# A change to a kernel

A Trainium2 kernel in Tile. Each change is traced through the code before it is run; then its result is given, and at the end why.

## The inputs

From the reference program:

~~~python
D_MODEL = 1024
BATCH = 1
SEQ = 512
DEPTH = 1
CHUNK = 64
Q_BLOCK = 128
HEAD_DIM = 64
N_HEADS_DSA = 8
N_HEADS_SB = 8
IDX_HEADS = 8
IDX_DIM = 64
TOPK_MAX = 256
N_REL_BUCKETS = 32
REL_MAX_DIST = 128
D_FF = 2816
CONV_WIDTH = 3
LN_EPS = 1e-5
DEEPNORM_ALPHA = (2.0 * DEPTH) ** 0.25
DEEPNORM_BETA = (8.0 * DEPTH) ** -0.25
WIDTH_DSA = N_HEADS_DSA * HEAD_DIM
WIDTH_SB = N_HEADS_SB * HEAD_DIM
IN_SIZES = (WIDTH_DSA, WIDTH_DSA, WIDTH_DSA, IDX_HEADS * IDX_DIM, IDX_DIM, IDX_HEADS,
            WIDTH_SB, WIDTH_SB, WIDTH_SB, D_MODEL, D_MODEL)
N_IN = sum(IN_SIZES)
IN_OFFSETS = tuple(int(o) for o in np.cumsum(IN_SIZES)[:-1])
kernel_name = 'hybrid_dsa_stickbreak_convffn_deepnorm'
_drawn_inputs = setup_inputs
def setup_inputs(seed: int = 0) -> dict:
    key = jax.random.key(seed)
    ks = jax.random.split(key, 16)
    f32 = jnp.float32
    nrm = lambda k, shape, scale: jax.random.normal(k, shape, f32) * scale
    return {
        'x': nrm(ks[0], (BATCH, SEQ, D_MODEL), 1.0),
        'rel_bias': nrm(ks[1], (N_REL_BUCKETS, N_HEADS_DSA), 0.5),
        'w_in': nrm(ks[2], (DEPTH, D_MODEL, N_IN), D_MODEL ** -0.5),
        'b_gates': nrm(ks[3], (DEPTH, 2, D_MODEL), 0.02),
        'w_branch_dsa': nrm(ks[4], (DEPTH, WIDTH_DSA, D_MODEL), WIDTH_DSA ** -0.5),
        'w_branch_sb': nrm(ks[5], (DEPTH, WIDTH_SB, D_MODEL), WIDTH_SB ** -0.5),
        'w_out': nrm(ks[6], (DEPTH, D_MODEL, D_MODEL), DEEPNORM_BETA * D_MODEL ** -0.5),
        'ln1_g': 1.0 + nrm(ks[7], (DEPTH, D_MODEL), 0.02),
        'ln1_b': nrm(ks[8], (DEPTH, D_MODEL), 0.02),
        'w_ffn_in': nrm(ks[9], (DEPTH, D_MODEL, 2 * D_FF), D_MODEL ** -0.5),
        'conv_w': nrm(ks[10], (DEPTH, CONV_WIDTH, D_FF), CONV_WIDTH ** -0.5),
        'conv_b': nrm(ks[11], (DEPTH, D_FF), 0.02),
        'w_ffn_out': nrm(ks[12], (DEPTH, D_FF, D_MODEL), DEEPNORM_BETA * D_FF ** -0.5),
        'ln2_g': 1.0 + nrm(ks[13], (DEPTH, D_MODEL), 0.02),
        'ln2_b': nrm(ks[14], (DEPTH, D_MODEL), 0.02),
    }
def setup_inputs(seed=0):
    import zlib
    import numpy as np
    out = dict(_drawn_inputs(seed))
    spreads = {}
    factors = {'rel_bias': 2.856,
     'b_gates': 33.916,
     'ln1_g': 2.73,
     'ln1_b': 2.835,
     'conv_b': 8.0,
     'ln2_g': 7.491,
     'ln2_b': 7.867}
    for name, (base, spread) in spreads.items():
        noise = np.random.default_rng([zlib.crc32(name.encode()), seed]).standard_normal(out[name].shape)
        drawn = base * np.exp(spread * noise) if base else spread * noise
        out[name] = __import__('jax').numpy.asarray(drawn.astype(out[name].dtype))
    for name, factor in factors.items():
        out[name] = (out[name] * factor).astype(out[name].dtype)
    return out
~~~

## The kernel

This version passes the check below.

~~~python
import math
from contextlib import ExitStack
import numpy as np
import concourse.bass as bass
import concourse.tile as tile
from concourse import mybir
from concourse.masks import make_identity
from concourse._compat import with_exitstack
F32 = mybir.dt.float32
F32R = mybir.dt.float32r
AF = mybir.ActivationFunctionType
ALU = mybir.AluOpType
PSUM = bass.MemoryType.PSUM
S = 512
D = 1024
DFF = 2816
H = 8
NB = 4
KC = D // 128
FC = DFF // 128
NREL = 640
ALPHA = 2.0 ** 0.25
EPS = 1e-5
NSEL = 128
BIG = 1.0e30
INVALID = -3.0e38
TAKEN = -3.3e38
OFF = {0: 0, 2: 128, 3: 512, 1: 1024}
ATT = 1280
def r32(ap):
    return ap.bitcast(F32)
class Stream:
    def __init__(self, nc, raw, ring, pieces, ahead_load, ahead_split):
        self.nc, self.raw, self.ring, self.pieces = nc, raw, ring, pieces
        self.al, self.asp = ahead_load, ahead_split
        self.loaded, self.split, self.used = {}, {}, 0
        self.nl = self.ns = 0
    def _advance(self, upto):
        nc = self.nc
        n = len(self.pieces)
        while self.nl < min(n, upto + self.al):
            key, src = self.pieces[self.nl]
            w = src.shape[-1]
            t = self.raw.tile([128, 1024], F32, tag="raw", name=f"raw_{self.nl}")
            nc.sync.dma_start(t[:, :w], src)
            self.loaded[self.nl] = (t, w)
            self.nl += 1
        while self.ns < min(n, upto + self.asp, self.nl):
            t, w = self.loaded.pop(self.ns)
            hi = self.ring.tile([128, 1024], F32R, tag="whi", name=f"whi_{self.ns}")
            lo = self.ring.tile([128, 1024], F32R, tag="wlo", name=f"wlo_{self.ns}")
            nc.scalar.activation(hi[:, :w], t[:, :w], AF.Copy)
            nc.vector.tensor_sub(lo[:, :w], t[:, :w], r32(hi[:, :w]))
            self.split[self.ns] = (hi, lo)
            self.ns += 1
    def get(self, key):
        i = self.used
        assert self.pieces[i][0] == key, (self.pieces[i][0], key)
        self._advance(i + 1)
        self.used += 1
        return self.split.pop(i)
@with_exitstack
def tile_block(ctx: ExitStack, tc: tile.TileContext, xT, xN, w_qi, w_ki, w_t, w_v, w_br, w_o, w_fi, w_fo,
               bg, cw, rel, onehot, lnp, out):
    nc = tc.nc
    def close(p):
        p.__exit__(None, None, None)
    def open_pool(name, side=None, **kw):
        c = tc.tile_pool(name=name, bufs=1, side=side, **kw)
        return c, c.__enter__()
    cst = ctx.enter_context(tc.tile_pool(name="cst", bufs=1))
    rawp = ctx.enter_context(tc.tile_pool(name="rawp", bufs=3))
    ring = ctx.enter_context(tc.tile_pool(name="ring", bufs=3))
    psA = ctx.enter_context(tc.tile_pool(name="psA", bufs=4, space=PSUM))
    psB = ctx.enter_context(tc.tile_pool(name="psB", bufs=4, space=PSUM))
    xc, xp = open_pool("xp", side="right")
    bc, bp = open_pool("bp")
    def pa(name):
        return psA.tile([128, 512], F32, tag="A", name=name)
    def pb(name):
        return psB.tile([128, 512], F32, tag="B", name=name)
    order = [(f"qi{k}", w_qi[k]) for k in range(KC)]
    order.append(("ki", w_ki))
    tchunk = [0]
    def add_t(key):
        order.append((key, w_t[tchunk[0]]))
        tchunk[0] += 1
    order += [(f"vs{g}", w_v[0, g]) for g in range(4)]
    add_t("qs0"), add_t("ks0")
    for p in range(4):
        if p < 3:
            add_t(f"qs{p+1}"), add_t(f"ks{p+1}")
        add_t(f"gb{2*p}"), add_t(f"gb{2*p+1}")
    add_t("qa0"), add_t("ka0")
    order += [(f"va{g}", w_v[1, g]) for g in range(4)]
    for p in range(4):
        order.append((f"bs{p}", w_br[1, p]))
        if p < 3:
            add_t(f"qa{p+1}"), add_t(f"ka{p+1}")
    for p in range(4):
        order.append((f"ba{p}", w_br[0, p]))
        add_t(f"ga{2*p}"), add_t(f"ga{2*p+1}")
    for f in range(FC):
        order.append((f"u{f}", w_fi[2 * f]))
        order.append((f"g{f}", w_fi[2 * f + 1]))
        if f >= 1 and f % 2 == 1:
            order.append((f"d0_{f//2}", w_fo[0, f // 2]))
    order += [(f"d1a_{i}", w_fo[1, i]) for i in range(FC // 2)]
    order += [(f"d1b_{i}", w_fo[1, i]) for i in range(FC // 2)]
    st = Stream(nc, rawp, ring, order, 3, 3)
    ident = cst.tile([128, 128], F32, name="ident")
    make_identity(nc, ident)
    first = cst.tile([128, 512], F32, name="first")
    nc.gpsimd.memset(first, 0.0)
    nc.gpsimd.affine_select(first, first, pattern=[[1, 512]], compare_op=ALU.not_equal, fill=1.0,
                            base=-383, channel_multiplier=-1)
    mhalf = cst.tile([128, 1], F32, name="mhalf")
    nc.gpsimd.memset(mhalf, -0.5)
    bgt = cst.tile([128, 16], F32, name="bgt")
    cwt = cst.tile([128, FC, 4], F32, name="cwt")
    xh, xl = [], []
    qps = [pa(f"qi_ps{n}") for n in range(4)]
    for k in range(KC):
        xr = bp.tile([128, 512], F32, tag="k", bufs=4, name=f"xr{k}")
        nc.sync.dma_start(xr, xT[k * 128:(k + 1) * 128, :])
        h = xp.tile([128, 512], F32R, tag="xh", bufs=KC, name=f"xh{k}")
        l = xp.tile([128, 512], F32R, tag="xl", bufs=KC, name=f"xl{k}")
        nc.scalar.activation(h, xr, AF.Copy)
        nc.vector.tensor_sub(l, xr, r32(h))
        xh.append(h)
        xl.append(l)
        wh, wl = st.get(f"qi{k}")
        for n in range(4):
            c = slice(n * 128, n * 128 + 128)
            nc.tensor.matmul(qps[n], wh[:, c], h, start=(k == 0), stop=False)
            nc.tensor.matmul(qps[n], wh[:, c], l, start=False, stop=False)
            nc.tensor.matmul(qps[n], wl[:, c], h, start=False, stop=(k == KC - 1))
    nc.gpsimd.dma_start(bgt, bg)
    nc.gpsimd.dma_start(cwt.rearrange("p a b -> p (a b)"), cw)
    oh = bp.tile([32, NREL], F32, tag="beta", bufs=2, name="oh")
    rb = cst.tile([32, H], F32, name="rb")
    nc.gpsimd.dma_start(oh, onehot)
    nc.gpsimd.dma_start(rb, rel)
    line = bp.tile([H, NREL], F32, tag="beta", bufs=2, name="line")
    for a, b in ((0, 512), (512, NREL)):
        ps = pb("line_ps")
        nc.tensor.matmul(ps[:H, :b - a], rb, oh[:, a:b], start=True, stop=True)
        nc.scalar.activation(line[:, a:b], ps[:H, :b - a], AF.Copy, scale=-1.0)
    s_line = nc.dram_tensor("s_line", (H, NREL), F32, kind="Internal").ap()
    s_win = nc.dram_tensor("s_win", (H, 128, 512), F32, kind="Internal").ap()
    nc.gpsimd.dma_start(s_line, line)
    nc.gpsimd.dma_start(s_win, bass.AP(tensor=s_line.tensor, offset=s_line.offset + 127,
                                       ap=[[NREL, H], [-1, 128], [1, 512]]))
    def proj_t(key, M=128):
        wh, wl = st.get(key)
        ps = pa(f"{key}_ps")
        for k in range(KC):
            c = slice(k * M, k * M + M)
            nc.tensor.matmul(ps[:M], wh[:, c], xh[k], start=(k == 0), stop=False)
            nc.tensor.matmul(ps[:M], wh[:, c], xl[k], start=False, stop=False)
            nc.tensor.matmul(ps[:M], wl[:, c], xh[k], start=False, stop=(k == KC - 1))
        return ps
    def stack_hl(ps, tag, bufs, name):
        a = bp.tile([128, 512], F32R, tag=tag, bufs=bufs, name=f"{name}a")
        b = bp.tile([128, 512], F32R, tag=tag, bufs=bufs, name=f"{name}b")
        nc.scalar.activation(a[0:64], ps[0:64], AF.Copy)
        nc.scalar.activation(b[64:128], ps[64:128], AF.Copy)
        nc.vector.tensor_sub(a[64:128], ps[0:64], r32(a[0:64]))
        nc.vector.tensor_sub(b[0:64], ps[64:128], r32(b[64:128]))
        return a, b
    def stack_dup(ps, scale, name):
        a = bp.tile([128, 2, 512], F32R, tag="q", bufs=4, name=f"{name}a")
        b = bp.tile([128, 2, 512], F32R, tag="q", bufs=4, name=f"{name}b")
        for t, own, oth in ((a, slice(0, 64), slice(64, 128)), (b, slice(64, 128), slice(0, 64))):
            nc.scalar.activation(t[own, 0], ps[own], AF.Copy, scale=scale)
            nc.vector.scalar_tensor_tensor(t[own, 1], ps[own], scale, r32(t[own, 0]), op0=ALU.mult, op1=ALU.subtract)
            nc.sync.dma_start(r32(t[oth]), r32(t[own]))
        return a, b
    def proj_v(which, name):
        pss = [pa(f"{name}_ps{i}") for i in range(NB)]
        for g in range(4):
            wh, wl = st.get(f"{which}{g}")
            for kk in range(2):
                k = 2 * g + kk
                c = slice(kk * 512, kk * 512 + 512)
                for i in range(NB):
                    r = slice(i * 128, i * 128 + 128)
                    nc.tensor.matmul(pss[i], xh[k][:, r], wh[:, c], start=(k == 0), stop=False)
                    nc.tensor.matmul(pss[i], xh[k][:, r], wl[:, c], start=False, stop=False)
                    nc.tensor.matmul(pss[i], xl[k][:, r], wh[:, c], start=False, stop=(k == KC - 1))
        vt = []
        for i in range(NB):
            v = bp.tile([128, H, 2, 64], F32R, tag="v", bufs=4, name=f"{name}{i}")
            src = pss[i].rearrange("p (h d) -> p h d", h=H)
            nc.scalar.activation(v[:, :, 0, :], src, AF.Copy)
            nc.vector.tensor_sub(v[:, :, 1, :], src, r32(v[:, :, 0, :]))
            vt.append(v)
        return vt
    qi = []
    for n in range(4):
        a = xp.tile([128, 512], F32R, tag="m", bufs=8, name=f"qi{n}a")
        b = xp.tile([128, 512], F32R, tag="m", bufs=8, name=f"qi{n}b")
        ps = qps[n]
        nc.scalar.activation(a[0:64], ps[0:64], AF.Copy)
        nc.scalar.activation(b[64:128], ps[64:128], AF.Copy)
        nc.vector.tensor_sub(a[64:128], ps[0:64], r32(a[0:64]))
        nc.vector.tensor_sub(b[0:64], ps[64:128], r32(b[64:128]))
        qi += [a, b]
    ps = proj_t("ki", M=72)
    kih = bp.tile([128, 512], F32R, tag="pt", bufs=8, name="kih")
    kil = bp.tile([128, 512], F32R, tag="pt", bufs=8, name="kil")
    wiT = bp.tile([8, 512], F32, tag="pt", bufs=8, name="wiT")
    nc.scalar.activation(wiT, ps[64:72], AF.Copy, scale=float(H) ** -0.5)
    for r in (slice(0, 64), slice(64, 128)):
        nc.scalar.activation(kih[r], ps[0:64], AF.Copy)
        nc.vector.tensor_sub(kil[r], ps[0:64], r32(kih[0:64]))
    wi = cst.tile([128, 3, H], F32, name="wi")
    ps = pb("wi_ps")
    for j in (1, 2, 3):
        nc.tensor.transpose(ps[:, (j - 1) * H:j * H], wiT[:, j * 128:j * 128 + 128], ident[:H, :H])
    nc.vector.tensor_copy(wi.rearrange("p a b -> p (a b)"), ps[:, :3 * H])
    score = {j: bp.tile([128, 128 * (j + 1)], F32, name=f"score{j}") for j in (1, 2, 3)}
    for h in range(H):
        for j in (1, 2, 3):
            N = 128 * (j + 1)
            ps = pb("dot_ps")
            r = slice(j * 128, j * 128 + 128)
            nc.tensor.matmul(ps[:, :N], qi[h][:, r], kih[:, :N], start=True, stop=False)
            nc.tensor.matmul(ps[:, :N], qi[h][:, r], kil[:, :N], start=False, stop=True)
            rl = bp.tile([128, 512], F32, tag="pt", bufs=8, name="relu")
            nc.scalar.activation(rl[:, :N], ps[:, :N], AF.Relu, scale=0.125)
            w = wi[:, j - 1, h:h + 1]
            if h == 0:
                nc.vector.tensor_scalar(score[j], rl[:, :N], w, None, op0=ALU.mult)
            else:
                nc.vector.scalar_tensor_tensor(score[j], rl[:, :N], w, score[j], op0=ALU.mult, op1=ALU.add)
    def select(j):
        N = 128 * (j + 1)
        sc = score[j]
        nc.gpsimd.memset(sc[0:64, N - 64:N], INVALID)
        for _ in range(NSEL // 8):
            m8 = bp.tile([128, 8], F32, tag="m8", bufs=2, name="m8")
            nc.vector.max(m8, sc)
            nc.vector.match_replace(sc, m8, sc, TAKEN)
        nc.vector.tensor_scalar(sc, sc, TAKEN, BIG, op0=ALU.not_equal, op1=ALU.mult)
    def attend(a, vt, h, ytmp):
        groups = (((0, 0),), ((1, 0), (3, 384)), ((2, 0),))
        pth, ptl = {}, {}
        for grp in groups:
            ps = pb("tr_ps")
            width = 0
            for i, o in grp:
                for j in range(i, NB):
                    c = OFF[j] + i * 128
                    nc.tensor.transpose(ps[:, o + (j - i) * 128:o + (j - i) * 128 + 128], a[:, c:c + 128], ident)
                width = max(width, o + 512 - 128 * i)
            th = bp.tile([128, 512], F32R, tag="pt", bufs=8, name="pth")
            tl = bp.tile([128, 512], F32R, tag="pt", bufs=8, name="ptl")
            nc.scalar.activation(th[:, :width], ps[:, :width], AF.Copy)
            nc.vector.tensor_sub(tl[:, :width], ps[:, :width], r32(th[:, :width]))
            for i, o in grp:
                pth[i] = th[:, o:o + 512 - 128 * i]
                ptl[i] = tl[:, o:o + 512 - 128 * i]
        ps = pb("av_ps")
        seq = [(i, t) for i in range(NB) for t in (pth, ptl)]
        for n, (i, t) in enumerate(seq):
            nc.tensor.matmul(ps[:, 128 * i:512], vt[i][:, h].rearrange("p a d -> p (a d)"), t[i],
                             start=(n == 0), stop=(n == len(seq) - 1))
        own = slice(64 * (h % 2), 64 * (h % 2) + 64)
        oth = slice(64 - 64 * (h % 2), 128 - 64 * (h % 2))
        tmp = bp.tile([128, 512], F32, tag="av", bufs=2, name="avt")
        nc.scalar.activation(tmp[own], ps[oth], AF.Copy)
        nc.vector.tensor_add(ytmp[own], ps[own], tmp[own])
    def finish_pair(ytmp, name):
        yh = xp.tile([128, 512], F32R, tag="y", bufs=10, name=f"{name}h")
        yl = xp.tile([128, 512], F32R, tag="y", bufs=10, name=f"{name}l")
        nc.scalar.activation(yh, ytmp, AF.Copy)
        nc.vector.tensor_sub(yl, ytmp, r32(yh))
        return yh, yl
    def sb_head(q, k, vt, h, ytmp):
        beta = bp.tile([128, ATT], F32, tag="beta", bufs=2, name="beta")
        keep = bp.tile([128, ATT + 1], F32, tag="keep", bufs=2, name="keep")
        nc.gpsimd.memset(keep[:, ATT:ATT + 1], 0.0)
        for grp in ((3,), (0, 2), (1,)):
            ps = pb("z_ps")
            o = 0
            for j in grp:
                N = 128 * (j + 1)
                for hl in range(2):
                    nc.tensor.matmul(ps[:, o:o + N], q[:, hl, j * 128:j * 128 + 128], k[:, :N],
                                     start=(hl == 0), stop=(hl == 1))
                o += N
            c = slice(OFF[grp[0]], OFF[grp[0]] + o)
            nc.scalar.activation(keep[:, c], ps[:, :o], AF.Sigmoid, scale=-0.125)
            nc.scalar.activation(beta[:, c], ps[:, :o], AF.Sigmoid, scale=0.125)
        for j in (0, 2, 3, 1):
            N = 128 * (j + 1)
            lo, hi = OFF[j], OFF[j] + N
            rev = keep[:, hi:lo:-1]
            nc.vector.tensor_tensor_scan(rev, rev, first[:, 512 - N:512][:, ::-1], 0.0, op0=ALU.mult, op1=ALU.max)
        nc.vector.tensor_mul(beta, beta, keep[:, 1:ATT + 1])
        attend(beta, vt, h, ytmp)
    def gate(key, col, pool, tag, bufs, name):
        ps = proj_t(key)
        g = pool.tile([128, 512], F32, tag=tag, bufs=bufs, name=name)
        nc.scalar.activation(g, ps, AF.Sigmoid, bias=bgt[:, col:col + 1])
        return g
    vt = proj_v("vs", "vs")
    qn = stack_dup(proj_t("qs0"), 1.0, "qs0")
    kn = stack_hl(proj_t("ks0"), "k", 4, "ks0")
    ys, m = [], []
    for p in range(4):
        q, k = qn, kn
        ytmp = bp.tile([128, 512], F32, tag="yt", bufs=2, name=f"yst{p}")
        sb_head(q[0], k[0], vt, 2 * p, ytmp)
        sb_head(q[1], k[1], vt, 2 * p + 1, ytmp)
        ys.append(finish_pair(ytmp, f"ys{p}"))
        if p < 3:
            qn = stack_dup(proj_t(f"qs{p+1}"), 1.0, f"qs{p+1}")
            kn = stack_hl(proj_t(f"ks{p+1}"), "k", 4, f"ks{p+1}")
        for n in (2 * p, 2 * p + 1):
            m.append(gate(f"gb{n}", 8 + n, xp, "m", 8, f"gb{n}"))
        if p < 3:
            select(p + 1)
    def dsa_head(q, k, vt, h, ytmp):
        win = bp.tile([128, 512], F32, tag="win", bufs=2, name="win")
        nc.gpsimd.dma_start(win, s_win[h])
        nc.gpsimd.memset(win[0:64, 448:512], BIG)
        bm = bp.tile([128, ATT + 1], F32, tag="keep", bufs=2, name="bm")
        for j in (1, 2, 3):
            N = 128 * (j + 1)
            nc.gpsimd.tensor_add(bm[:, OFF[j]:OFF[j] + N], win[:, 512 - N:512], score[j])
        lg = bp.tile([128, ATT], F32, tag="beta", bufs=2, name="lg")
        mn = bp.tile([128, NB], F32, tag="mn", bufs=2, name="mn")
        sm = bp.tile([128, NB], F32, tag="sm", bufs=2, name="sm")
        rs = bp.tile([128, NB], F32, tag="rs", bufs=2, name="rs")
        for grp in ((3,), (0, 2), (1,)):
            ps = pb("l_ps")
            o = 0
            for j in grp:
                N = 128 * (j + 1)
                for hl in range(2):
                    nc.tensor.matmul(ps[:, o:o + N], q[:, hl, j * 128:j * 128 + 128], k[:, :N],
                                     start=(hl == 0), stop=(hl == 1))
                c = slice(OFF[j], OFF[j] + N)
                b = win[:, 384:512] if j == 0 else bm[:, c]
                nc.vector.tensor_tensor_reduce(out=lg[:, c], in0=ps[:, o:o + N], in1=b, scale=1.0, scalar=3.0e38,
                                               op0=ALU.add, op1=ALU.min, accum_out=mn[:, j:j + 1])
                nc.scalar.activation(lg[:, c], lg[:, c], AF.Exp, scale=-1.0, bias=mn[:, j:j + 1],
                                     accum_out=sm[:, j:j + 1])
                o += N
        nc.vector.reciprocal(rs, sm)
        for j in range(NB):
            c = slice(OFF[j], OFF[j] + 128 * (j + 1))
            nc.vector.tensor_scalar(lg[:, c], lg[:, c], rs[:, j:j + 1], None, op0=ALU.mult)
        attend(lg, vt, h, ytmp)
    def branch(br, key, ys, p, use):
        wh, wl = st.get(f"{key}{p}")
        for nn in range(2):
            ps = pa(f"{key}_ps")
            for k in range(4):
                c = slice(nn * 512 + k * 128, nn * 512 + k * 128 + 128)
                nc.tensor.matmul(ps, wh[:, c], ys[k][0], start=(k == 0), stop=False)
                nc.tensor.matmul(ps, wh[:, c], ys[k][1], start=False, stop=False)
                nc.tensor.matmul(ps, wl[:, c], ys[k][0], start=False, stop=(k == 3))
            use(2 * p + nn, ps)
    def use_s(n, ps):
        nc.vector.tensor_mul(m[n], ps, m[n])
    qn = stack_dup(proj_t("qa0"), -0.125, "qa0")
    kn = stack_hl(proj_t("ka0"), "k", 4, "ka0")
    vt = proj_v("va", "va")
    ya = []
    for p in range(4):
        q, k = qn, kn
        ytmp = bp.tile([128, 512], F32, tag="yt", bufs=2, name=f"yat{p}")
        dsa_head(q[0], k[0], vt, 2 * p, ytmp)
        dsa_head(q[1], k[1], vt, 2 * p + 1, ytmp)
        branch(1, "bs", ys, p, use_s)
        ya.append(finish_pair(ytmp, f"ya{p}"))
        if p < 3:
            qn = stack_dup(proj_t(f"qa{p+1}"), -0.125, f"qa{p+1}")
            kn = stack_hl(proj_t(f"ka{p+1}"), "k", 4, f"ka{p+1}")
    close(bc)
    cc, cp = open_pool("cp", reuse_waits="tile")
    mh = [None] * 8
    ml = [None] * 8
    def use_a(n, ps):
        ga = cp.tile([128, 512], F32, tag="ga", bufs=2, name=f"ga{n}")
        nc.scalar.activation(ga, gps[n], AF.Sigmoid, bias=bgt[:, n:n + 1])
        nc.vector.tensor_mul(ga, ps, ga)
        nc.vector.tensor_add(ga, ga, m[n])
        mh[n] = cp.tile([128, 512], F32R, tag="mh", bufs=8, name=f"mh{n}")
        ml[n] = cp.tile([128, 512], F32R, tag="ml", bufs=8, name=f"ml{n}")
        nc.scalar.activation(mh[n], ga, AF.Copy)
        nc.vector.tensor_sub(ml[n], ga, r32(mh[n]))
    gps = {}
    for p in range(4):
        wh_wl = st.get(f"ba{p}")
        for n in (2 * p, 2 * p + 1):
            gps[n] = proj_t(f"ga{n}")
            ps = pa("ba_ps")
            wh, wl = wh_wl
            for k in range(4):
                c = slice((n % 2) * 512 + k * 128, (n % 2) * 512 + k * 128 + 128)
                nc.tensor.matmul(ps, wh[:, c], ya[k][0], start=(k == 0), stop=False)
                nc.tensor.matmul(ps, wh[:, c], ya[k][1], start=False, stop=False)
                nc.tensor.matmul(ps, wl[:, c], ya[k][0], start=False, stop=(k == 3))
            use_a(n, ps)
    close(xc)
    dc, dp = open_pool("dp", side="right", reuse_waits="tile")
    def bcast(row, tag):
        t = dp.tile([128, D], F32, tag=tag, name=f"ln{row}")
        nc.gpsimd.dma_start(t, bass.AP(tensor=lnp.tensor, offset=lnp.offset + row * D, ap=[[0, 128], [1, D]]))
        return t
    def norm_stats(r, parts):
        mv = dp.tile([128, 2], F32, tag="mv", bufs=2, name="mv")
        nc.vector.bn_aggr(mv, parts)
        rstd = dp.tile([128, 1], F32, tag="rstd", bufs=2, name="rstd")
        nc.vector.tensor_scalar(rstd, mv[:, 1:2], EPS, None, op0=ALU.add)
        nc.gpsimd.tensor_tensor(rstd, rstd, mhalf, op=ALU.pow)
        return mv, rstd
    def norm_apply(dst, r, mv, rstd, g, b, c):
        nc.vector.scalar_tensor_tensor(dst[:, c], r[:, c], mv[:, 0:1], g[:, c], op0=ALU.subtract, op1=ALU.mult)
        nc.vector.scalar_tensor_tensor(dst[:, c], dst[:, c], rstd, b[:, c], op0=ALU.mult, op1=ALU.add)
    g1, b1 = bcast(0, "lg"), bcast(1, "lb")
    x1h = dp.tile([128, KC, S], F32R, name="x1h")
    x1l = dp.tile([128, KC, S], F32R, name="x1l")
    woh, wol = [], []
    for k in range(KC):
        t = rawp.tile([128, 1024], F32, tag="raw", name=f"wo{k}")
        nc.sync.dma_start(t, w_o[k])
        hh = cp.tile([128, 1024], F32R, tag="woh", bufs=8, name=f"woh{k}")
        ll = cp.tile([128, 1024], F32R, tag="wol", bufs=8, name=f"wol{k}")
        nc.scalar.activation(hh, t, AF.Copy)
        nc.vector.tensor_sub(ll, t, r32(hh))
        woh.append(hh)
        wol.append(ll)
    x1 = []
    for j in range(NB):
        r = dp.tile([128, D], F32, tag="r", bufs=NB, name=f"r{j}")
        nc.gpsimd.dma_start(r, xN[j * 128:(j + 1) * 128, :])
        t0 = slice(j * 128, j * 128 + 128)
        parts = dp.tile([128, 2, 6], F32, tag="parts", bufs=2, name="parts")
        for nh in range(2):
            c = slice(nh * 512, nh * 512 + 512)
            ps = pb("o_ps")
            for k in range(KC):
                nc.tensor.matmul(ps, mh[k][:, t0], woh[k][:, c], start=(k == 0), stop=False)
                nc.tensor.matmul(ps, mh[k][:, t0], wol[k][:, c], start=False, stop=False)
                nc.tensor.matmul(ps, ml[k][:, t0], woh[k][:, c], start=False, stop=(k == KC - 1))
            nc.vector.scalar_tensor_tensor(r[:, c], r[:, c], ALPHA, ps, op0=ALU.mult, op1=ALU.add)
            nc.vector.bn_stats(parts[:, nh], r[:, c])
        mv, rstd = norm_stats(r, parts)
        for nh in range(2):
            c = slice(nh * 512, nh * 512 + 512)
            norm_apply(r, r, mv, rstd, g1, b1, c)
            ps = pb("xt_ps")
            for k in range(4):
                kk = nh * 4 + k
                nc.tensor.transpose(ps[:, k * 128:k * 128 + 128], r[:, kk * 128:kk * 128 + 128], ident)
            src = ps.rearrange("p (k t) -> p k t", k=4)
            nc.scalar.activation(x1h[:, nh * 4:nh * 4 + 4, t0], src, AF.Copy)
            nc.vector.tensor_sub(x1l[:, nh * 4:nh * 4 + 4, t0], src, r32(x1h[:, nh * 4:nh * 4 + 4, t0]))
        x1.append(r)
    close(cc)
    ec, ep = open_pool("ep", reuse_waits="tile")
    g2, b2 = bcast(2, "lg"), bcast(3, "lb")
    def ffn_in(w, ps, c):
        wh, wl = w
        for k in range(KC):
            kc = slice(k * 128, k * 128 + 128)
            nc.tensor.matmul(ps[:, c], wh[:, kc], x1h[:, k, c], start=(k == 0), stop=False)
            nc.tensor.matmul(ps[:, c], wh[:, kc], x1l[:, k, c], start=False, stop=False)
            nc.tensor.matmul(ps[:, c], wl[:, kc], x1h[:, k, c], start=False, stop=(k == KC - 1))
    hh, hl = [], []
    def activate(f, ups, gps_):
        u = ep.tile([128, S + 2], F32, tag="u", bufs=2, name="u")
        nc.gpsimd.memset(u[:, 0:2], 0.0)
        nc.scalar.activation(u[:, 2:S + 2], ups, AF.Copy)
        c = ep.tile([128, S], F32, tag="c", bufs=2, name="c")
        nc.vector.tensor_scalar(c, u[:, 0:S], cwt[:, f, 0:1], None, op0=ALU.mult)
        nc.vector.scalar_tensor_tensor(c, u[:, 1:S + 1], cwt[:, f, 1:2], c, op0=ALU.mult, op1=ALU.add)
        nc.vector.scalar_tensor_tensor(c, u[:, 2:S + 2], cwt[:, f, 2:3], c, op0=ALU.mult, op1=ALU.add)
        nc.scalar.activation(c, c, AF.Gelu_apprx_tanh, bias=cwt[:, f, 3:4])
        nc.vector.tensor_mul(c, gps_, c)
        a = ep.tile([128, S], F32R, tag="hh", bufs=FC, name=f"hh{f}")
        b = ep.tile([128, S], F32R, tag="hl", bufs=FC, name=f"hl{f}")
        nc.scalar.activation(a, c, AF.Copy)
        nc.vector.tensor_sub(b, c, r32(a))
        hh.append(a)
        hl.append(b)
    def ffn_out(f, w, pss, blocks):
        wh, wl = w
        c = slice((f % 2) * 512, (f % 2) * 512 + 512)
        for j in blocks:
            r = slice(j * 128, j * 128 + 128)
            nc.tensor.matmul(pss[j], hh[f][:, r], wh[:, c], start=(f == 0), stop=False)
            nc.tensor.matmul(pss[j], hh[f][:, r], wl[:, c], start=False, stop=False)
            nc.tensor.matmul(pss[j], hl[f][:, r], wh[:, c], start=False, stop=(f == FC - 1))
    full, t_lo, t_hi = slice(0, S), slice(0, 256), slice(256, 512)
    p0 = {}
    for f in range(FC):
        wu = st.get(f"u{f}")
        ups = pa("u_ps")
        if f < 1:
            ffn_in(wu, ups, t_lo)
        else:
            ffn_in(wu, ups, full)
        wg = st.get(f"g{f}")
        gps_ = pa("g_ps")
        if f < 1:
            ffn_in(wg, gps_, t_lo)
            ffn_in(wu, ups, t_hi)
            ffn_in(wg, gps_, t_hi)
        else:
            ffn_in(wg, gps_, full)
        activate(f, ups, gps_)
        if f % 2 == 1:
            if f == 1:
                p0 = {j: pb(f"d0_ps{j}") for j in range(NB)}
            wd = st.get(f"d0_{f//2}")
            ffn_out(f - 1, wd, p0, range(NB))
            ffn_out(f, wd, p0, range(NB))
    parts2 = []
    for j in range(NB):
        pt = dp.tile([128, 2, 6], F32, tag="parts2", bufs=NB, name="parts2")
        nc.vector.scalar_tensor_tensor(x1[j][:, 0:512], x1[j][:, 0:512], ALPHA, p0[j], op0=ALU.mult, op1=ALU.add)
        nc.vector.bn_stats(pt[:, 0], x1[j][:, 0:512])
        parts2.append(pt)
    def finish(j, ps):
        r = x1[j]
        nc.vector.scalar_tensor_tensor(r[:, 512:1024], r[:, 512:1024], ALPHA, ps, op0=ALU.mult, op1=ALU.add)
        nc.vector.bn_stats(parts2[j][:, 1], r[:, 512:1024])
        mv, rstd = norm_stats(r, parts2[j])
        for nh in range(2):
            c = slice(nh * 512, nh * 512 + 512)
            norm_apply(r, r, mv, rstd, g2, b2, c)
            nc.sync.dma_start(out[j * 128:(j + 1) * 128, c], r[:, c])
    for tag, blocks in (("a", (0, 1, 2)), ("b", (3,))):
        p1 = {j: pa(f"d1_ps{j}") for j in blocks}
        for i in range(FC // 2):
            wd = st.get(f"d1{tag}_{i}")
            ffn_out(2 * i, wd, p1, blocks)
            ffn_out(2 * i + 1, wd, p1, blocks)
        for j in blocks:
            finish(j, p1[j])
    close(ec)
    close(dc)
def _buckets():
    starts = [0, 1, 2, 3, 4, 5, 6, 7, 8, 12, 16, 23, 32, 46, 64, 91]
    m = np.zeros((32, NREL), np.float32)
    for u in range(NREL):
        rel = u - (S - 1)
        b = max(i for i, s in enumerate(starts) if s <= abs(rel))
        m[b + (16 if rel > 0 else 0), u] = 1.0
    return m
def _layout(inp):
    c = np.ascontiguousarray
    def chunk(w, a, n=128):
        return w[:, a:a + n].reshape(-1, 128, n).transpose(1, 0, 2).reshape(128, -1)
    x, w_in = inp["x"][0], inp["w_in"][0]
    o = np.cumsum([0, 512, 512, 512, 512, 64, 8, 512, 512, 512, 1024, 1024])
    qa, ka, va, qi, ki, _, qs, ks, vs, ga, gb = (int(v) for v in o[:11])
    t = [(qs, 0), (ks, 0)]
    for p in range(4):
        if p < 3:
            t += [(qs, p + 1), (ks, p + 1)]
        t += [(gb, 2 * p), (gb, 2 * p + 1)]
    t += [(qa, 0), (ka, 0)]
    for p in range(3):
        t += [(qa, p + 1), (ka, p + 1)]
    t += [(ga, n) for n in range(8)]
    w_v = [w_in[:, a:a + 512].reshape(4, 2, 128, 512).transpose(0, 2, 1, 3).reshape(4, 128, 1024) for a in (vs, va)]
    w_br = []
    for w in (inp["w_branch_dsa"][0], inp["w_branch_sb"][0]):
        w_br.append(w.reshape(4, 128, 4, 2, 128).transpose(2, 1, 3, 0, 4).reshape(4, 128, 1024))
    fi = inp["w_ffn_in"][0]
    w_fi = [chunk(fi, (f // 2) * 128 + (f % 2) * DFF) for f in range(2 * FC)]
    w_fo = inp["w_ffn_out"][0].reshape(FC // 2, 2, 128, 2, 512).transpose(3, 0, 2, 1, 4).reshape(2, FC // 2, 128, 1024)
    cw = np.concatenate([inp["conv_w"][0], inp["conv_b"]], 0)
    return [
        ("xT", c(x.T)),
        ("xN", c(x)),
        ("w_qi", c(w_in[:, qi:qi + 512].reshape(KC, 128, 512))),
        ("w_ki", c(chunk(w_in, ki, 72))),
        ("w_t", c(np.stack([chunk(w_in, a + 128 * n) for a, n in t]))),
        ("w_v", c(np.stack([np.stack(list(w)) for w in (w_v[0], w_v[1])]))),
        ("w_br", c(np.stack(w_br))),
        ("w_o", c(inp["w_out"][0].reshape(KC, 128, 1024))),
        ("w_fi", c(np.stack(w_fi))),
        ("w_fo", c(w_fo)),
        ("bg", c(inp["b_gates"][0].reshape(16, 128).T)),
        ("cw", c(cw.reshape(4, FC, 128).transpose(2, 1, 0).reshape(128, 4 * FC))),
        ("rel", c(inp["rel_bias"])),
        ("onehot", _buckets()),
        ("lnp", c(np.stack([inp["ln1_g"][0], inp["ln1_b"][0], inp["ln2_g"][0], inp["ln2_b"][0]]))),
    ]
def kernel(**inputs):
    import concourse.bacc as _bacc
    import concourse.tile as _tile
    from concourse import mybir as _mybir
    from concourse.bass_utils import run_bass_kernel_spmd as _run
    nc = _bacc.Bacc("TRN2", target_bir_lowering=False, num_devices=1)
    arrays, args = {}, []
    for name, a in _layout({k: np.asarray(v) for k, v in inputs.items()}):
        arrays[f"in_{name}_dram"] = a
        args.append(nc.dram_tensor(f"in_{name}_dram", a.shape, _mybir.dt.from_np(a.dtype), kind="ExternalInput").ap())
    args.append(nc.dram_tensor("out_0_dram", (S, D), F32, kind="ExternalOutput").ap())
    with _tile.TileContext(nc) as tc:
        tile_block(tc, *args)
    r = _run(nc, [arrays], core_ids=[0])
    return r.results[0]["out_0_dram"].reshape(1, S, D)
~~~

## The check

Each version is built for the chip and then run in the instruction-level simulator with its race detector on. The run must end, and the outputs must be finite and agree with the reference within bounds. A version can fail by a data race, a semaphore race, a deadlock, NaN or inf, wrong values, a read of memory that it has not written, or a refusal by the build. The simulator fills memory that was never written with NaN and refuses most reads of bytes that still belong to an earlier tile. Tile gives a tile its slot at its first write; tiles of one tag take their slots in the order in which the code first writes them, while other ready work may be reordered; a deadlock over slots is found when the kernel is built.

## Change 1, to the kernel above

~~~diff
--- before.py
+++ after.py
@@ -25,13 +25,16 @@
 BIG = 1.0e30
 INVALID = -3.0e38
 TAKEN = -3.3e38
+POOL_LO = ()
 OFF = {0: 0, 2: 128, 3: 512, 1: 1024}
 ATT = 1280
 def r32(ap):
     return ap.bitcast(F32)
 class Stream:
-    def __init__(self, nc, raw, ring, pieces, ahead_load, ahead_split):
+    def __init__(self, nc, raw, ring, pieces, ahead_load, ahead_split, place=None, lo_on_pool=()):
         self.nc, self.raw, self.ring, self.pieces = nc, raw, ring, pieces
+        self.place = place or {}
+        self.lo_on_pool = set(lo_on_pool)
         self.al, self.asp = ahead_load, ahead_split
         self.loaded, self.split, self.used = {}, {}, 0
         self.nl = self.ns = 0
@@ -47,10 +50,15 @@
             self.nl += 1
         while self.ns < min(n, upto + self.asp, self.nl):
             t, w = self.loaded.pop(self.ns)
-            hi = self.ring.tile([128, 1024], F32R, tag="whi", name=f"whi_{self.ns}")
-            lo = self.ring.tile([128, 1024], F32R, tag="wlo", name=f"wlo_{self.ns}")
+            key = self.pieces[self.ns][0]
+            if key in self.place:
+                hi, lo = self.place[key](key)
+            else:
+                hi = self.ring.tile([128, 1024], F32R, tag="whi", name=f"whi_{self.ns}")
+                lo = self.ring.tile([128, 1024], F32R, tag="wlo", name=f"wlo_{self.ns}")
             nc.scalar.activation(hi[:, :w], t[:, :w], AF.Copy)
-            nc.vector.tensor_sub(lo[:, :w], t[:, :w], r32(hi[:, :w]))
+            eng = nc.gpsimd if key in self.lo_on_pool else nc.vector
+            eng.tensor_sub(lo[:, :w], t[:, :w], r32(hi[:, :w]))
             self.split[self.ns] = (hi, lo)
             self.ns += 1
     def get(self, key):
@@ -100,14 +108,17 @@
     for p in range(4):
         order.append((f"ba{p}", w_br[0, p]))
         add_t(f"ga{2*p}"), add_t(f"ga{2*p+1}")
+    order += [(f"wo{k}", w_o[k]) for k in range(KC)]
     for f in range(FC):
         order.append((f"u{f}", w_fi[2 * f]))
         order.append((f"g{f}", w_fi[2 * f + 1]))
         if f >= 1 and f % 2 == 1:
             order.append((f"d0_{f//2}", w_fo[0, f // 2]))
     order += [(f"d1a_{i}", w_fo[1, i]) for i in range(FC // 2)]
-    order += [(f"d1b_{i}", w_fo[1, i]) for i in range(FC // 2)]
-    st = Stream(nc, rawp, ring, order, 3, 3)
+    again = (0, 1, 2, 7)
+    order += [(f"d1b_{i}", w_fo[1, i]) for i in again]
+    place = {}
+    st = Stream(nc, rawp, ring, order, 3, 3, place, POOL_LO)
     ident = cst.tile([128, 128], F32, name="ident")
     make_identity(nc, ident)
     first = cst.tile([128, 512], F32, name="first")
@@ -320,8 +331,8 @@
             kn = stack_hl(proj_t(f"ks{p+1}"), "k", 4, f"ks{p+1}")
         for n in (2 * p, 2 * p + 1):
             m.append(gate(f"gb{n}", 8 + n, xp, "m", 8, f"gb{n}"))
-        if p < 3:
-            select(p + 1)
+        if p > 0:
+            select(p)
     def dsa_head(q, k, vt, h, ytmp):
         win = bp.tile([128, 512], F32, tag="win", bufs=2, name="win")
         nc.gpsimd.dma_start(win, s_win[h])
@@ -382,6 +393,11 @@
             kn = stack_hl(proj_t(f"ka{p+1}"), "k", 4, f"ka{p+1}")
     close(bc)
     cc, cp = open_pool("cp", reuse_waits="tile")
+    def place_wo(key):
+        return (cp.tile([128, 1024], F32R, tag="woh", bufs=8, name=f"{key}h"),
+                cp.tile([128, 1024], F32R, tag="wol", bufs=8, name=f"{key}l"))
+    for k in range(KC):
+        place[f"wo{k}"] = place_wo
     mh = [None] * 8
     ml = [None] * 8
     def use_a(n, ps):
@@ -423,45 +439,49 @@
         nc.vector.scalar_tensor_tensor(dst[:, c], r[:, c], mv[:, 0:1], g[:, c], op0=ALU.subtract, op1=ALU.mult)
         nc.vector.scalar_tensor_tensor(dst[:, c], dst[:, c], rstd, b[:, c], op0=ALU.mult, op1=ALU.add)
     g1, b1 = bcast(0, "lg"), bcast(1, "lb")
-    x1h = dp.tile([128, KC, S], F32R, name="x1h")
-    x1l = dp.tile([128, KC, S], F32R, name="x1l")
-    woh, wol = [], []
-    for k in range(KC):
-        t = rawp.tile([128, 1024], F32, tag="raw", name=f"wo{k}")
-        nc.sync.dma_start(t, w_o[k])
-        hh = cp.tile([128, 1024], F32R, tag="woh", bufs=8, name=f"woh{k}")
-        ll = cp.tile([128, 1024], F32R, tag="wol", bufs=8, name=f"wol{k}")
-        nc.scalar.activation(hh, t, AF.Copy)
-        nc.vector.tensor_sub(ll, t, r32(hh))
-        woh.append(hh)
-        wol.append(ll)
-    x1 = []
+    wo = [st.get(f"wo{k}") for k in range(KC)]
+    x1 = [dp.tile([128, D], F32, tag="r", bufs=NB, name=f"r{j}") for j in range(NB)]
     for j in range(NB):
-        r = dp.tile([128, D], F32, tag="r", bufs=NB, name=f"r{j}")
-        nc.gpsimd.dma_start(r, xN[j * 128:(j + 1) * 128, :])
+        nc.sync.dma_start(x1[j], xN[j * 128:(j + 1) * 128, :])
+    qc, qp = open_pool("qp", side="right", reuse_waits="tile")
+    x1h = qp.tile([128, KC, S], F32R, name="x1h")
+    x1l = qp.tile([128, KC, S], F32R, name="x1l")
+    def out_proj(j):
         t0 = slice(j * 128, j * 128 + 128)
-        parts = dp.tile([128, 2, 6], F32, tag="parts", bufs=2, name="parts")
+        pss = []
         for nh in range(2):
             c = slice(nh * 512, nh * 512 + 512)
             ps = pb("o_ps")
             for k in range(KC):
-                nc.tensor.matmul(ps, mh[k][:, t0], woh[k][:, c], start=(k == 0), stop=False)
-                nc.tensor.matmul(ps, mh[k][:, t0], wol[k][:, c], start=False, stop=False)
-                nc.tensor.matmul(ps, ml[k][:, t0], woh[k][:, c], start=False, stop=(k == KC - 1))
-            nc.vector.scalar_tensor_tensor(r[:, c], r[:, c], ALPHA, ps, op0=ALU.mult, op1=ALU.add)
+                nc.tensor.matmul(ps, mh[k][:, t0], wo[k][0][:, c], start=(k == 0), stop=False)
+                nc.tensor.matmul(ps, mh[k][:, t0], wo[k][1][:, c], start=False, stop=False)
+                nc.tensor.matmul(ps, ml[k][:, t0], wo[k][0][:, c], start=False, stop=(k == KC - 1))
+            pss.append(ps)
+        return pss
+    def first_norm(j, pss):
+        r = x1[j]
+        parts = dp.tile([128, 2, 6], F32, tag="parts", bufs=2, name="parts")
+        for nh in range(2):
+            c = slice(nh * 512, nh * 512 + 512)
+            nc.vector.scalar_tensor_tensor(r[:, c], r[:, c], ALPHA, pss[nh], op0=ALU.mult, op1=ALU.add)
             nc.vector.bn_stats(parts[:, nh], r[:, c])
         mv, rstd = norm_stats(r, parts)
         for nh in range(2):
-            c = slice(nh * 512, nh * 512 + 512)
-            norm_apply(r, r, mv, rstd, g1, b1, c)
+            norm_apply(r, r, mv, rstd, g1, b1, slice(nh * 512, nh * 512 + 512))
+    def turn(j):
+        t0 = slice(j * 128, j * 128 + 128)
+        for nh in range(2):
             ps = pb("xt_ps")
             for k in range(4):
                 kk = nh * 4 + k
-                nc.tensor.transpose(ps[:, k * 128:k * 128 + 128], r[:, kk * 128:kk * 128 + 128], ident)
+                nc.tensor.transpose(ps[:, k * 128:k * 128 + 128], x1[j][:, kk * 128:kk * 128 + 128], ident)
             src = ps.rearrange("p (k t) -> p k t", k=4)
             nc.scalar.activation(x1h[:, nh * 4:nh * 4 + 4, t0], src, AF.Copy)
             nc.vector.tensor_sub(x1l[:, nh * 4:nh * 4 + 4, t0], src, r32(x1h[:, nh * 4:nh * 4 + 4, t0]))
-        x1.append(r)
+    for j in range(NB):
+        first_norm(j, out_proj(j))
+        if j >= 1:
+            turn(j - 1)
     close(cc)
     ec, ep = open_pool("ep", reuse_waits="tile")
     g2, b2 = bcast(2, "lg"), bcast(3, "lb")
@@ -489,38 +509,48 @@
         nc.vector.tensor_sub(b, c, r32(a))
         hh.append(a)
         hl.append(b)
-    def ffn_out(f, w, pss, blocks):
+    def ffn_out(f, w, pss, blocks, start, stop):
         wh, wl = w
         c = slice((f % 2) * 512, (f % 2) * 512 + 512)
         for j in blocks:
             r = slice(j * 128, j * 128 + 128)
-            nc.tensor.matmul(pss[j], hh[f][:, r], wh[:, c], start=(f == 0), stop=False)
+            nc.tensor.matmul(pss[j], hh[f][:, r], wh[:, c], start=start, stop=False)
             nc.tensor.matmul(pss[j], hh[f][:, r], wl[:, c], start=False, stop=False)
-            nc.tensor.matmul(pss[j], hl[f][:, r], wh[:, c], start=False, stop=(f == FC - 1))
+            nc.tensor.matmul(pss[j], hl[f][:, r], wh[:, c], start=False, stop=stop)
     full, t_lo, t_hi = slice(0, S), slice(0, 256), slice(256, 512)
+    w0 = [st.get("u0"), st.get("g0"), st.get("u1")]
+    ps0 = [pa("u_ps"), pa("g_ps"), pa("u_ps")]
+    for w, ps in zip(w0, ps0):
+        ffn_in(w, ps, t_lo)
+    turn(NB - 1)
+    for w, ps in zip(w0, ps0):
+        ffn_in(w, ps, t_hi)
     p0 = {}
     for f in range(FC):
-        wu = st.get(f"u{f}")
-        ups = pa("u_ps")
-        if f < 1:
-            ffn_in(wu, ups, t_lo)
+        if f == 0:
+            ups, gps_ = ps0[0], ps0[1]
         else:
-            ffn_in(wu, ups, full)
-        wg = st.get(f"g{f}")
-        gps_ = pa("g_ps")
-        if f < 1:
-            ffn_in(wg, gps_, t_lo)
-            ffn_in(wu, ups, t_hi)
-            ffn_in(wg, gps_, t_hi)
-        else:
-            ffn_in(wg, gps_, full)
+            if f == 1:
+                ups = ps0[2]
+            else:
+                ups = pa("u_ps")
+                ffn_in(st.get(f"u{f}"), ups, full)
+            gps_ = pa("g_ps")
+            ffn_in(st.get(f"g{f}"), gps_, full)
         activate(f, ups, gps_)
         if f % 2 == 1:
             if f == 1:
                 p0 = {j: pb(f"d0_ps{j}") for j in range(NB)}
             wd = st.get(f"d0_{f//2}")
-            ffn_out(f - 1, wd, p0, range(NB))
-            ffn_out(f, wd, p0, range(NB))
+            ffn_out(f - 1, wd, p0, range(NB), f == 1, False)
+            ffn_out(f, wd, p0, range(NB), False, f == FC - 1)
+    close(qc)
+    wc, wp = open_pool("wp", side="right", reuse_waits="tile")
+    def place_d1(key):
+        return (wp.tile([128, 1024], F32R, tag="dh", bufs=4, name=f"{key}h"),
+                wp.tile([128, 1024], F32R, tag="dl", bufs=4, name=f"{key}l"))
+    for i in (3, 4, 5, 6):
+        place[f"d1a_{i}"] = place_d1
     parts2 = []
     for j in range(NB):
         pt = dp.tile([128, 2, 6], F32, tag="parts2", bufs=NB, name="parts2")
@@ -536,14 +566,21 @@
             c = slice(nh * 512, nh * 512 + 512)
             norm_apply(r, r, mv, rstd, g2, b2, c)
             nc.sync.dma_start(out[j * 128:(j + 1) * 128, c], r[:, c])
-    for tag, blocks in (("a", (0, 1, 2)), ("b", (3,))):
-        p1 = {j: pa(f"d1_ps{j}") for j in blocks}
-        for i in range(FC // 2):
-            wd = st.get(f"d1{tag}_{i}")
-            ffn_out(2 * i, wd, p1, blocks)
-            ffn_out(2 * i + 1, wd, p1, blocks)
-        for j in blocks:
-            finish(j, p1[j])
+    p1 = {j: pa(f"d1_ps{j}") for j in range(3)}
+    kept = {}
+    for i in range(FC // 2):
+        kept[i] = st.get(f"d1a_{i}")
+        ffn_out(2 * i, kept[i], p1, range(3), i == 0, False)
+        ffn_out(2 * i + 1, kept[i], p1, range(3), False, i == FC // 2 - 1)
+    p1[3] = pa("d1_ps3")
+    last = (10, 9, 8, 3, 4, 5, 6) + again
+    for n, i in enumerate(last):
+        wd = st.get(f"d1b_{i}") if i in again else kept[i]
+        ffn_out(2 * i, wd, p1, (3,), n == 0, False)
+        ffn_out(2 * i + 1, wd, p1, (3,), False, n == len(last) - 1)
+    for j in range(NB):
+        finish(j, p1[j])
+    close(wc)
     close(ec)
     close(dc)
 def _buckets():
@@ -606,7 +643,7 @@
         arrays[f"in_{name}_dram"] = a
         args.append(nc.dram_tensor(f"in_{name}_dram", a.shape, _mybir.dt.from_np(a.dtype), kind="ExternalInput").ap())
     args.append(nc.dram_tensor("out_0_dram", (S, D), F32, kind="ExternalOutput").ap())
-    with _tile.TileContext(nc) as tc:
+    with _tile.TileContext(nc, schedule_with_timeline_sim=True) as tc:
         tile_block(tc, *args)
     r = _run(nc, [arrays], core_ids=[0])
     return r.results[0]["out_0_dram"].reshape(1, S, D)
~~~

### Trace

1. Hunks in order.
- `POOL_LO = ()`: an empty constant.
- `Stream.__init__`: new `place`, `lo_on_pool`; `self.place = place or {}`.
- `_advance`: keys in `self.place` get their tiles from a callback, others from ring tags `whi`/`wlo` (pool `ring`, bufs=3); the engine for `lo` is chosen by key.
- `order`: `wo0..7` join the stream; `d1b` shrinks to (0, 1, 2, 7); `place = {}` is passed to `Stream`.
- `select(p)` for p>0 replaces `select(p + 1)` for p<3.
- `place_wo` allocates `cp` tags `woh`/`wol` (bufs 8) and is registered in `place`.
- `wo` comes from eight `st.get` calls; `x1` loads on sync; new pool `qp` holds `x1h`/`x1l`; `out_proj`, `first_norm`, `turn` on psB tag B, with `turn` one block late.
- `ffn_out` takes explicit `start`/`stop`; `w0` (u0, g0, u1) is held across `t_lo`, `turn(3)` and `t_hi`; `qp` closes; pool `wp` gets tags `dh`/`dl`, registered for `d1a_3..6`.
- Final stage: `kept` weights are reused for block 3 in the order `last`.
- `schedule_with_timeline_sim=True`.

2. `POOL_LO` is empty, so `key in self.lo_on_pool` is always false. Every `tensor_sub` stays on `nc.vector`, and no GpSimd instruction is added.

3. Do the registrations in `place` reach the stream? The caller writes `place = {}` and then `Stream(..., place, POOL_LO)`. The constructor writes `self.place = place or {}`. At that moment `place` is empty, and an empty dict is false in Python, so the expression yields the new literal `{}`. `self.place` is therefore a different object from the caller's `place`. The later lines `place[f"wo{k}"] = place_wo` and `place[f"d1a_{i}"] = place_d1` fill only the caller's dict. No printed line assigns `st.place` again. So `if key in self.place` is false for every key, `place_wo` and `place_d1` are never called, and every piece goes to `self.ring.tile(..., tag="whi")` and `tag="wlo"`, with three slots per tag.

4. Stream lookahead, to fix the trace order. `get` for index i calls `_advance(i + 1)`. Loads run while `nl < i + 4`, splits while `ns < min(n, i + 4, nl)`. Each `get(i)` thus traces the split of piece i+3. A ring tile i+3 needs a free slot among three, which in first-write order means that one of the earlier three live tiles has been released, and a release depends on all accessors of the tile. In the passing code the longest hold was `ba{p}`, `ga{2p}`, `ga{2p+1}`: three tiles, and all readers of these can run without a fourth. That fits.

5. `wo = [st.get(f"wo{k}") for k in range(KC)]` under step 3. Let wo0 be stream index a. The eight pieces a..a+7 are all `whi`/`wlo` tiles. Their readers are in `out_proj(j)`:
`nc.tensor.matmul(ps, mh[k][:, t0], wo[k][0][:, c], start=(k == 0), ...)` for j = 0..3, nh = 0..1, k = 0..7.
- `whi` for wo0, wo1, wo2 take the three slots once the `ga`/`ba` tiles are released.
- `whi` for wo3 is first written by `nc.scalar.activation(hi[:, :w], t[:, :w], AF.Copy)` and needs a slot.
- wo0 is released only after its last reader: j=3, nh=1, k=0. The same holds for wo1 (k=1) and wo2 (k=2).

Can those last readers run before wo3 exists? There are 8 `o_ps` tiles (4 blocks × 2 halves), all from `pb`, tag B, four slots. A slot is taken at the k=0 matmul, and tiles of the tag are first written in code order: o_ps(0,0), o_ps(0,1), o_ps(1,0), o_ps(1,1), then the two `xt_ps` of `turn(0)`, then o_ps(2,0), and so on.
- Even with free reordering, the four first groups can advance only to k=2; k=3 reads wo3.
- o_ps(0,0) is released after `scalar_tensor_tensor(r[:, c], r[:, c], ALPHA, pss[nh], ...)`, which needs k=0..7 done, hence wo3.
- `xt_ps` of `turn(0)` needs a B slot and also `x1[0]` after `first_norm(0)`, which needs the same sums.
- o_ps(3,1) comes after these in tag order, so the last reader of wo0 cannot start.

The cycle is: write of wo3 waits for release of wo0, wo1 or wo2; each waits for o_ps(3,1); that waits for a B slot and for `turn(0)`; these wait for o_ps(0,0) to finish; that waits for wo3. No ordering of ready work breaks it, since eight weight tiles must be live together and three slots exist. This is a deadlock over slots, found when the kernel is built.

6. Does anything fail earlier in tracing? Key order: `ga7` is followed by `wo0..7`, `u0`, `g0`, `u1`, `g1`, `d0_0`. The gets are wo0..7, then `w0` = u0, g0, u1, then at f=1 `g1` and `d0_0`; f=2 takes u2, g2. The tail is `d1a_0..10`, then `d1b_0, 1, 2, 7`, and `last` ends with `again` in the same order. The assert in `get` holds throughout. Pools on the right side open as dp, qp, close qp, open wp, close wp, close dp, which is nested. `wp` stays empty because `place_d1` is never called, and `cp` loses `woh`/`wol`, so space shrinks there. What `schedule_with_timeline_sim` does is not in the printed lines.

7. `select(p)` for p = 1, 2, 3 still covers j = 1, 2, 3, once each, all traced before the first `dsa_head` reads `score[j]`. Only timing moves.

8. `w0` and `ps0`. Three ring pieces are held, with three psA tiles; their readers are the `t_lo` and `t_hi` matmuls, which need `turn(3)` on psB but no fourth ring tile. `t_lo` reads columns 0:256, written by `turn(0)` and `turn(1)` in the loop. `t_hi` reads 256:512, written by `turn(2)` (j=3 trip) and `turn(NB - 1)` before it. The `t_hi` group's `start=(k == 0)` clears the bank's bits; the Trainium skill, PSUM — Partial Sum Buffer, states that this clears bits and leaves data, and the `t_lo` group has already ended with its `stop`, so columns 0:256 survive.

9. `ffn_out` flags for `p0`: `start` is true only for f−1=0 at f=1, `stop` only at f=21. Each block has its own bank. For `p1[3]`, `last` has 11 entries covering 0..10 once each, with `start` at n=0 and `stop` at n=10. The sums are complete.

10. `kept` under step 3. `d1a_3..6`, `d1a_8..10` are all ring tiles read again for block 3. In `last`, kept[10] opens the group on `p1[3]` and kept[3] is read at n=3, after kept[10], [9], [8] in the same accumulation. With d1a_3, 4, 5 holding the three slots until then, d1a_6 gets none, and d1a_10 never arrives. This is a second slot cycle of the same cause, later in the program.

11. Weighing. The fault of steps 3 and 5 follows from one printed line, `self.place = place or {}`, together with the empty dict at construction, and it holds on every schedule. Tile tracks all accesses to these ring tiles, so a slot is not handed over while readers remain, which rules out a stale read or race in place of the stall. Step 10 repeats the cycle later. The other hunks close. The forecast is a deadlock over the `whi`/`wlo` slots at `wo3`, reported at build.

Verdict before the run: it deadlocks (chance of passing: 2 in 100).

### Result

The version deadlocked.

~~~text
DeadlockException: Deadlock detected!
Tile whi_60_3531 (needed by I-3533, InstActivation from kernel.py::59) is waiting for a slot of tag 'whi' of pool 'ring' (bufs=3); all of that tag's slots are held by whi_57_3413, whi_58_3419, whi_59_3471.
Tile ln2_3892 (needed by I-3893, InstDMACopy from kernel.py::429) is waiting for a slot of tag 'lg' of pool 'dp' (bufs=1); all of that tag's slots are held by ln0_3525.
Tile ln3_3894 (needed by I-3895, InstDMACopy from kernel.py::429) is waiting for a slot of tag 'lb' of pool 'dp' (bufs=1); all of that tag's slots are held by ln1_3527.
Tile raw_63_3547 (needed by I-3548, InstDMACopy from kernel.py::48) is waiting for a slot of tag 'raw' of pool 'rawp' (bufs=3); all of that tag's slots are held by raw_60_3529, raw_61_3535, raw_62_3541.
If the tiles on a line above must be live at the same time, raise bufs= for their tag or give some of them another tag.
  line 646, in kernel: with _tile.TileContext(nc, schedule_with_timeline_sim=True) as tc:
~~~

## Trying a fix

Steps 3 and 5 found this fault. Counted through `order`, `wo0` is piece 57, so `whi_60` is `wo3`, shut out by `wo0` to `wo2` (`whi_57` to `whi_59`). The `lg`, `lb` and `raw_63` lines follow from it. The stream must keep the caller's dict.

~~~diff
--- before.py
+++ after.py
@@ -34,5 +34,5 @@
     def __init__(self, nc, raw, ring, pieces, ahead_load, ahead_split, place=None, lo_on_pool=()):
         self.nc, self.raw, self.ring, self.pieces = nc, raw, ring, pieces
-        self.place = place or {}
+        self.place = {} if place is None else place
         self.lo_on_pool = set(lo_on_pool)
         self.al, self.asp = ahead_load, ahead_split
~~~

`wo0` to `wo7` now use eight `cp` slots, and `d1a_3` to `d1a_6` four `wp` slots; both callbacks are registered before those pieces are split. The ring then keeps only `d1a_8` to `d1a_10`, which block 3 reads first, freeing slots for the `d1b` pieces. The risk is space: `cst`, `rawp`, `ring`, `cp` and `xp` come to about 207 KiB per partition, but the passing kernel had the same pools open together. Chance of passing: 90 in 100.

The patched version passed the check.

The run confirms that keeping the caller's dict ends the stall, and that the pools fit; it was not run on a chip. The patch cures the fault and gives up no part of the change. It does not prove any other hunk alone, nor the second cycle of step 10. `st.place = place` after the `Stream(...)` line would mend it as well.

## Why change 1 failed

The rule comes from the message: tiles that must be live together need as many slots in the tag that they really get. It is joined here by a rule of Python: `or` tests whether a dict is empty, not whether it was passed. Before the change the `wo` weights never went through the stream: they were allocated directly from `cp`, tags `woh`/`wol` with bufs=8.

On a chip. The build stops while the instructions are being ordered, so no program exists and nothing reaches a chip.

The trace in hindsight. Step 3 decided it, and step 5 followed it to the cycle; both hold. The open point of step 6, what `schedule_with_timeline_sim` does, did not change the outcome; the patched version keeps that option. The second cycle of step 10, over `kept`, does not appear in the message and was not run on its own. The patched version does not have it, since `d1a_3` to `d1a_6` then live in `wp`.

To carry over. When a change holds streamed tiles across several uses by routing them through a dict filled after construction, check that the constructor keeps the same object (`x or {}` replaces an empty dict). Then count the tiles live together under the tag they really get against its `bufs`.
